# A change to a kernel

A Trainium2 kernel in raw Bass. Each change is traced through the code before it is run; then its result is given, and at the end why.

## The inputs

From the reference program:

~~~python
D_MODEL = 1024
BATCH = 1
SEQ = 256
DEPTH = 2
MEM_LEN = 256
N_EVEN = (DEPTH + 1) // 2
N_ODD = DEPTH // 2
MIX_WIDTH = D_MODEL
A_WIDTH = MIX_WIDTH // 2
A_CONV = 3
B_WIDTH = MIX_WIDTH - A_WIDTH
POOL_WINDOWS = (2, 4, 8, 16)
B_GROUP = B_WIDTH // len(POOL_WINDOWS)
IN_COLS = 3 * A_WIDTH + B_WIDTH
C_CONV = 31
XATTN_HEADS = 4
XATTN_HEAD_DIM = D_MODEL // XATTN_HEADS
D_FF = ((8 * D_MODEL // 3 + 255) // 256) * 256
N_EXPERTS = 8
TOP_K = 2
D_FF_EXPERT = 7 * D_MODEL // 2
EPS = 1e-6
HEAD_DIM = 64
ROPE_DIM = HEAD_DIM // 4
ROPE_THETA = 500000.0
NORM_EPS = 1e-6
NEG_INF = -1e30
FORCE_SCORE = 1e6
MOBA_HEADS = D_MODEL // (2 * HEAD_DIM)
MOBA_BLOCK = 256
MOBA_TOPK = 3
MOBA_QCHUNK = 32
DIFF_HEADS = D_MODEL // (4 * HEAD_DIM)
DIFF_VDIM = 2 * HEAD_DIM
DIFF_QCHUNK = 128
MOBA_W = MOBA_HEADS * HEAD_DIM
DIFF_QK_W = DIFF_HEADS * 2 * HEAD_DIM
DIFF_V_W = DIFF_HEADS * DIFF_VDIM
EVEN_IN = 3 * MOBA_W + 2 * DIFF_QK_W + DIFF_V_W
EVEN_MIX = MOBA_W + DIFF_V_W
def setup_inputs(seed=0):
    out = dict(first_inputs(seed))
    for name, value in second_inputs(seed + 1).items():
        if name != "x":
            out[name + "_2"] = value
    return out
def setup_inputs(seed=0):
    import zlib
    import numpy as np
    out = dict(_drawn_inputs(seed))
    spreads = {}
    factors = {'ev_pool_scale': 3.487,
     'od_ln_g': 2.895,
     'od_ln_b': 3.144,
     'xa_norm': 8.0,
     'xa_norm_mem': 3.671,
     'norm1_g_2': 8.0,
     'norm2_g_2': 4.464,
     'final_g_2': 8.281,
     'ev_lambda_2': 8.0,
     'ev_subln_g_2': 8.0,
     'od_cmp_pos_2': 5.312,
     'od_cmp_b1_2': 52.304,
     'od_cmp_b2_2': 64.0,
     'moe_bg_2': 8.0,
     'moe_be_2': 8.0}
    for name, (base, spread) in spreads.items():
        noise = np.random.default_rng([zlib.crc32(name.encode()), seed]).standard_normal(out[name].shape)
        drawn = base * np.exp(spread * noise) if base else spread * noise
        out[name] = jnp.asarray(drawn.astype(out[name].dtype))
    for name, factor in factors.items():
        out[name] = (out[name] * factor).astype(out[name].dtype)
    return out
~~~

## The kernel

This version passes the check below. Parts that the changes do not touch are left out, as marked.

~~~python
from contextlib import ExitStack
import concourse.bass as bass
import numpy as np
from concourse import mybir
F32 = mybir.dt.float32
I32 = mybir.dt.int32
BF16 = mybir.dt.bfloat16
ALU = mybir.AluOpType
ACT = mybir.ActivationFunctionType
AX = mybir.AxisListType
P = 128
T = 256
TC = T // P
D = 1024
KD = D // P
# ... lines 16 to 22 left out
E1, E1_FF = 8, 3584
# ... lines 24 to 27 left out
CMP_L, CMP_S, CMP_F = 32, 16, 256
NCMP = (T - CMP_L) // CMP_S + 1
# ... lines 30 to 33 left out
WBLK = 512
SLOT = KD * WBLK
HSTEP = 512
HC = HSTEP // P
CONST = {}
def _lay(**parts):
    at = 0
# ... lines 41 to 47 left out
TOP = 2
CAPS = [min(T, TOP * T // (i + 1) + 1 & ~1) for i in range(E1)]
# ... lines 50 to 52 left out
        at, n = CONST[name]
# ... lines 54 to 119 left out
        self.b, self.n, self.freed, self.before = b, n, freed, before
class Block:
    def __init__(self, slot, landed, loads):
        self.slot, self.landed, self.loads = slot, landed, loads
        self.release = None
class Stage:
    pass
def stacked_blocks_kernel(nc, A, consts_dram, counts_dram, slots_dram, out):
    with ExitStack() as ctx:
# ... lines 129 to 134 left out
        xn = sb("xn", [P, KD, T])
        memT = sb("memT", [P, KD, T])
        z = sb("z", [P, 16, T])
        kT = sb("kT", [P, KD, T])
        vtok = sb("vtok", [P, TC, D])
        sq = sb("sq", [P, KD, T])
# ... lines 141 to 164 left out
        order = sb("order", [1, E1], I32)
# ... lines 166 to 175 left out
        hid = att[:, 0:2 * HC * T].rearrange("p (n j t) -> p n j t", n=2, j=HC)
        sg = att[:, 8 * T:10 * T].rearrange("p (n t) -> p n t", n=2)
# ... lines 178 to 185 left out
        rows = sq.rearrange("p a t -> p (a t)")[:, 0:ROW_TILES * P].rearrange("p (n d) -> p n d", n=ROW_TILES)
        counts = kT[:, 0:4, :]
        pool_w = vtok.rearrange("p c d -> p (c d)")[:, 0:4 * P].rearrange("p (g d) -> p g d", g=4)
        memn = sq
        xn_tok = vtok
# ... lines 191 to 198 stand in the diff
        load_rank = kT[:, 7, 32:32 + E1]
        slot = kT[:, 7, 64:64 + TC * E1].rearrange("p (c e) -> p c e", c=TC)
        weight = kT[:, 7, 96:96 + TC * E1].rearrange("p (c e) -> p c e", c=TC)
        order_f = kT[:, 7, 128:128 + E1]
# ... lines 203 to 209 stand in the diff
            at, n = CONST[name]
            return const[:, at:at + n]
        def col(name, k, n=1):
            at = ROW_AT[name] + k
            return cols[:, at:at + n]
# ... lines 215 to 218 left out
        bank_full = [sem(f"bank_full{b}") for b in range(8)]
        bank_free = [sem(f"bank_free{b}") for b in range(8)]
        tokens_landed = sem("tokens_landed")
# ... lines 222 to 225 left out
        h_ready = sem("h_ready")
# ... lines 227 to 235 left out
        sg_ready = sem("sg_ready")
        hid_ready = sem("hid_ready")
        hid_used = sem("hid_used")
        ada_ready = sem("ada_ready")
# ... lines 240 to 251 left out
        xtok_ready = sem("xtok_ready")
        gather_ready = sem("gather_ready")
        gathered = sem("gathered")
        y_ready = sem("y_ready")
        scatter_ready = sem("scatter_ready")
# ... lines 257 to 269 left out
        tally = {}
        free_n = [0] * 8
        last_fill = [None] * 8
        def fill(b, freed=None):
            bank_n[b] += 1
            if freed is None:
                free_n[b] += 1
                freed = (bank_free[b], free_n[b])
            last_fill[b] = Fill(b, bank_n[b], freed, last_fill[b])
            return last_fill[b]
        turn_at = [0]
        def fill_turn(freed=None):
            turn_at[0] = (turn_at[0] + 1) % 4
            return fill(turn_at[0], freed)
        def count(sem, n):
            at = tally.get(sem.name, 0)
            tally[sem.name] = at + n
            return at
        def counted(sem):
            return tally.get(sem.name, 0)
        blocks = []
        slot_n = [0] * SLOTS
        def block(*loads):
            s = len(blocks) % SLOTS
            slot_n[s] += len(loads)
            b = Block(s, 16 * slot_n[s], loads)
            blocks.append(b)
            return b
# ... lines 298 to 301 left out
        def col_load(W, at, n=WBLK, to=0):
            src = W[:, at:at + n].rearrange("(k p) n -> p k n", p=P)
            return lambda b: (kblk(b)[:, :, to:to + n], src)
        def row_load(W, at, n=WBLK, to=0):
            src = W[at:at + n, :].rearrange("(k p) n -> p k n", p=P)
# ... lines 307 to 331 left out
        def norm(h_at, to_xn=True):
            st = Stage()
            st.h = h_at
            st.sq = count(sq_ready, 4)
            st.var = count(var_ready, 1)
            st.xn = count(xn_ready, KD) if to_xn else None
            st.fill = fill_turn((var_ready, st.var + 1))
# ... lines 339 to 347 stand in the diff
            n_sg = 0
            for s in range(n_steps):
                x = Stage()
# ... lines 351 to 379 stand in the diff
            count(sg_ready, n_sg), count(hid_used, n_steps)
            return st
        turn_fills = [fill_turn((h_ready, count(h_ready, 1) + 1)) for _ in range(8)]
        col_fills = [fill_turn((cols_ready, i + 1)) for i in range(2)]
# ... lines 384 to 432 left out
        def ffn_load(s, n):
            gu, at = A["ev_ffn_gu"][0], s * HSTEP
            return [col_load(gu, at, n)], [col_load(gu, D_FF + at, n)]
        def y_fills():
# ... lines 437 to 443 stand in the diff
        pw1 = Stage()
        pw1.units = []
        for i in range(4):
            b = block(col_load(A["od_pw1_w"][0], i * T, T), col_load(A["od_pw1_w"][0], D + i * T, T, T))
            fs = [fill_turn((glu_ready, 2 * i + 2)), fill_turn((sg_ready, count(sg_ready, 2) + 2))]
            pw1.units += [(b, u, fs[u]) for u in range(2)]
            b.release = (bank_full[fs[1].b], fs[1].n)
        pw1.sg = counted(sg_ready) - KD
# ... lines 452 to 454 left out
        conv.sq, conv.root = count(sq_ready, 4), count(var_ready, 1)
# ... lines 456 to 459 left out
        norm_moe = norm(cross1.out.end)
        route1 = Stage()
        route1.fill = fill_turn()
# ... lines 463 to 504 stand in the diff
            st = Stage()
            st.l = l
            st.norm = norm(h_at)
            st.route = Stage()
# ... lines 509 to 511 left out
            st.route.bfills = [fill_turn((comb_ready, count(comb_ready, 1) + 1)) for _ in range(E2 // 2)]
            def pair(W, s):
                return [(lambda e, j: lambda b: (kblk(b)[:, :, j * E2_FF:(j + 1) * E2_FF],
                                                 W[l, e].rearrange("(k p) n -> p k n", p=P)))(2 * s + j, j)
# ... lines 516 to 522 stand in the diff
            return st
        W2 = A["ev_w_in_2"][0]
        ev2 = Stage()
        ev2.norm = norm(counted(h_ready))
# ... lines 527 to 559 left out
        ev2.sq, ev2.root = count(sq_ready, 2), count(var_ready, DIFF_H)
# ... lines 561 to 571 left out
        b.release = (bank_full[fs[1].b], fs[1].n)
        od2.kc, od2.vc = Stage(), Stage()
        od2.kc.units, od2.vc.units = [(b, 0, fs[0])], [(b, 1, fs[1])]
# ... lines 575 to 635 left out
        for name, n, t in ROWS:
            src, r0 = vector_rows(name), ROW_AT[name] % P
# ... lines 638 to 661 left out
        block_ = ctx.enter_context(nc.Block())
        @block_.sync
        def _(sp):
# ... lines 665 to 685 stand in the diff
        @block_.gpsimd
        def _(pool):
            nc.gpsimd.memset(ones[:], 1.0).then_inc(ones_set, 1)
            nc.gpsimd.memset(zeros[:], 0.0).then_inc(ones_set, 1)
            n = 0
            for i in range(CONV_POOL):
# ... lines 692 to 697 left out
                for j in range(1, C_CONV):
# ... lines 699 to 702 left out
                    last = nc.gpsimd.tensor_tensor(y, y, conv_tmp[:, i, :], ALU.add)
                    last.then_inc(pool_step if j < C_CONV - 1 else conv_ready, 1)
# ... lines 705 to 708 left out
        def _(pe):
            def open_bank(f):
                if f.before is not None:
                    pe.wait_ge(*f.before.freed)
                return PSB[f.b]
            def landed(b):
                pe.wait_ge(slot_landed[b.slot], b.landed)
# ... lines 716 to 751 left out
            def pe_attention(st):
# ... lines 753 to 769 left out
                def values(j):
# ... lines 771 to 780 left out
                    if j.last:
                        mm.then_inc(bank_full[j.o_fill.b], 1)
# ... lines 783 to 797 left out
            def pe_cross(st, own_kv):
                pe_norm(st.norm)
                if own_kv:
                    pe_memory_kv(st.kv)
                pe_linear(st.q, xn, normed(st.norm))
# ... lines 803 to 809 stand in the diff
                    ps = open_bank(f)
# ... lines 811 to 817 stand in the diff
                landed(x.down)
                if weighted:
                    pe.wait_ge(hid_ready, st.hid + x.at + x.n)
                else:
                    for f in x.units:
                        pe.wait_ge(*f.freed)
                for j in range(x.n):
                    for m in range(KD):
                        mm = nc.tensor.matmul(PSB[st.y[m // 2].b][:, m % 2 * T:(m % 2 + 1) * T],
# ... lines 827 to 864 stand in the diff
                        for u, (u0, w) in enumerate(st.tiles):
                            mm = nc.tensor.matmul(ps[:, k % 2 * T:(k % 2 + 1) * T], y_slot[0:w, u, k * P:(k + 1) * P],
                                                  scatter[0:w, u, :], start=u == 0, stop=u == len(st.tiles) - 1)
                    mm.then_inc(bank_full[f.b], 1)
# ... lines 869 to 873 left out
            def close_y(st):
                for f in st.y:
                    nc.tensor.matmul(PSB[f.b], zeros[:, 0:P], zeros[:], start=False, stop=True,
                                     skip_group_check=True).then_inc(bank_full[f.b], 1)
            def ada_sums(adas):
                for a in adas:
                    pe.wait_ge(ada_ready, a.n + 1)
                    ps = open_bank(a.fill)
                    for j in range(WBLK // P):
                        mm = nc.tensor.matmul(ps[:, j:j + 1], ada_acc(a.i)[:, j * P:(j + 1) * P], ones[:, 0:1],
                                              start=True, stop=True)
                    mm.then_inc(bank_full[a.fill.b], 1)
            def pe_route(st, W, n, bias=None):
# ... lines 887 to 893 left out
                mm.then_inc(bank_full[st.fill.b], 1)
# ... lines 895 to 969 left out
            sums(conv.var, sq, lambda k: pe.wait_ge(sq_ready, conv.sq + k // 2 + 1) if k % 2 == 0 else None)
# ... lines 971 to 975 left out
            for i, f in enumerate(xtok_fills):
# ... lines 977 to 980 left out
                mm.then_inc(bank_full[f.b], 1)
# ... lines 982 to 989 left out
            mm.then_inc(bank_full[route1.sort_fill.b], 1)
            pe.wait_ge(sort_ready, 1)
            pe_spread(route1.bfills[:E1 // 2], weight)
# ... lines 993 to 1011 stand in the diff
            pe_linear(r[0], xn, normed(ev2.norm))
            pe_linear(r[1], xn, None)
            rotate(r[0], 0)
            pe_token_linear(ev2.va, xn)
# ... lines 1016 to 1023 left out
            nc.tensor.matmul(ps[:, 0:2], ones[0:1, :], lam[0:1, 6:8], start=True, stop=True)\
                .then_inc(bank_full[ev2.lam_fill.b], 1)
# ... lines 1026 to 1028 left out
            for i, f in enumerate(ev2.sub_fills):
                pe.wait_ge(sq_ready, ev2.sq + i // 2 + 1)
                ps = open_bank(f)
                nc.tensor.matmul(ps[:, 0:T], ones[:], sq[:, i, :], start=True, stop=True).then_inc(bank_full[f.b], 1)
# ... lines 1033 to 1108 left out
        def _(act):
            def full(f):
                act.wait_ge(bank_full[f.b], f.n)
                return PSB[f.b]
# ... lines 1113 to 1134 left out
            def act_attention(st):
                def exps(j):
                    act.wait_ge(score_ready, st.score + j.i + 1)
                    p = p_att[:, j.i % PBUF]
                    for c in range(TC):
                        ins = nc.scalar.activation(p[:, c, 0:j.W], p[:, c, 0:j.W], ACT.Exp,
                                                   bias=mx[:, j.i % PBUF, c:c + 1], accum_out=den[:, j.i % PBUF, c:c + 1])
                    ins.then_inc(exp_ready, 1)
# ... lines 1143 to 1149 left out
                def output(j):
                    if j.last:
                        ps = full(j.o_fill)
                        src, dst = j.evac
# ... lines 1154 to 1156 left out
                        nc.scalar.copy(dst, ps).then_inc(mix_ready, 1)
# ... lines 1158 to 1170 left out
            def act_cross(st, own_kv):
                normalise(st.norm)
                if own_kv:
# ... lines 1174 to 1188 stand in the diff
                    nc.scalar.copy(z[:, 2 * u:2 * u + 2, :], full(f).rearrange("p (c t) -> p c t", c=2))\
                        .then_inc(comb_ready, 1)
            def act_route(st, *parts):
                act.wait_ge(route_step, st.step + 1)
                for v in parts:
                    ins = nc.scalar.activation(v, v, ACT.Exp)
                ins.then_inc(route_step, 1)
# ... lines 1196 to 1200 left out
            act.dma_start(x_tok, A["x"][0].rearrange("(c p) d -> p c d", p=P)).then_inc(tokens_landed, 16)
            act.dma_start(const[:], consts_dram).then_inc(const_landed, 16)
            act.dma_start(m_tok, A["mem"][0].rearrange("(c p) d -> p c d", p=P)).then_inc(tokens_landed, 16)
            for dst, src in SMALL:
                act.dma_start(dst, src).then_inc(small_landed, 16)
            for i, f in enumerate(col_fills):
                full(f)
                for t in range(4 * i, min(4 * i + 4, ROW_TILES)):
                    n = ROW_FILL[t]
                    ins = nc.scalar.copy(cols[:, t * P:t * P + n], PSB[f.b][:, t % 4 * P:t % 4 * P + n])
                ins.then_inc(cols_ready, 1)
# ... lines 1212 to 1214 left out
            act.wait_ge(xn_ready, norm_ev.xn + KD)
            squares(norm_mem, memT)
            copy_units(ev_in, pairs(z))
            for i, f in enumerate(pool_fills):
                full(f)
                for g in range(2 * i, 2 * i + 2):
                    ins = nc.scalar.activation(mixed[:, 4 + g, :], PSB[f.b][:, g % 2 * T:(g % 2 + 1) * T], ACT.Identity,
                                               scale=col("ev_pool_scale", g))
                ins.then_inc(pooled_out, 1)
# ... lines 1224 to 1228 left out
            for i in range(4):
# ... lines 1230 to 1233 left out
                for c in range(2):
                    nc.scalar.activation(sg[:, c, :], PSB[f.b][:, c * T:(c + 1) * T], ACT.Sigmoid,
                                         bias=col("od_pw1_b", KD + 2 * i + c)).then_inc(sg_ready, 1)
# ... lines 1237 to 1248 left out
            act.dma_start(slot_const, slots_dram).then_inc(slots_landed, 16)
            act_route(route1, flat(0, TC, E1))
            for i, f in enumerate(xtok_fills):
# ... lines 1252 to 1265 stand in the diff
            nc.scalar.activation(lam[0:1, 4:6], lam[0:1, 2:4], ACT.Exp).then_inc(lam_step, 1)
            r = ev2.ropes
            copy_units(r[0], pairs(z))
# ... lines 1269 to 1285 left out
            for i, st in enumerate(od2.kv):
# ... lines 1287 to 1289 left out
                for b, c, f in st.vu:
                    nc.scalar.copy(vtok[:, c, i * KW:(i + 1) * KW], full(f)[:, 0:KW]).then_inc(proj_ready, 1)
# ... lines 1292 to 1294 left out
            for i, st in enumerate(od2.kv):
                for u, f in enumerate(st.dup_fills):
                    nc.scalar.copy(kT[:, 4 * i + 2 * u:4 * i + 2 * u + 2, :],
                                   full(f).rearrange("p (c t) -> p c t", c=2)).then_inc(dup_ready, 1)
# ... lines 1299 to 1321 left out
        def _(dve):
# ... lines 1323 to 1331 left out
            def full(f):
                dve.wait_ge(bank_full[f.b], f.n)
                return PSB[f.b]
# ... lines 1335 to 1387 left out
            def dve_attention(st):
                def scores(j):
# ... lines 1390 to 1393 left out
                    if j.mask is None:
                        ins = nc.vector.tensor_scalar(p, ps, j.scale, None, ALU.mult)
                    else:
                        ins = nc.vector.scalar_tensor_tensor(p, ps, j.scale, j.mask, ALU.mult, ALU.add)
                    ins.then_inc(bank_free[j.s_fill.b], 1)
# ... lines 1399 to 1402 left out
                def probs(j):
# ... lines 1404 to 1409 left out
                    for c in range(TC):
                        ins = nc.vector.tensor_scalar(p[:, c, :], p[:, c, :], d[:, c:c + 1], None, ALU.mult)
                    ins.then_inc(prob_ready, 1)
# ... lines 1413 to 1423 left out
            def dve_cross(st, own_kv):
                normalise(st.norm, vec("xa_norm", st.l * KD))
                if own_kv:
                    norm_memory(st.l)
# ... lines 1428 to 1434 stand in the diff
                    dve.wait_ge(*st.before)
# ... lines 1436 to 1451 stand in the diff
                    ins = nc.vector.scalar_tensor_tensor(scatter[0:w, u, :], z[0:w, E1 + st.i, :], token_no[0:w, u:u + 1],
                                                         z[0:w, st.i, :], ALU.is_equal, ALU.mult)
                ins.then_inc(scatter_ready, 1)
            def add_scattered(st):
                dve.wait_ge(h_ready, st.h)
                for i, f in enumerate(st.out):
                    hp = h[:, 2 * i:2 * i + 2, :]
                    nc.vector.tensor_tensor(hp, full(f).rearrange("p (c t) -> p c t", c=2), hp, ALU.add)\
                        .then_inc(h_ready, 1)
            def ada_columns(adas):
                for a in adas:
                    l, b = a.i // ADA_BLOCKS, a.i % ADA_BLOCKS
                    c0 = b * (WBLK // P)
                    nc.vector.tensor_tensor(mod[:, l].rearrange("p m k -> p (m k)")[:, c0:c0 + 4], full(a.fill)[:, 0:4],
                                            col("ada_b_2", l * 6 * KD + c0, 4), ALU.add)\
                        .then_inc(bank_free[a.fill.b], 1)
            def ada_sum(adas):
                for a in adas:
                    dve.wait_ge(slot_landed[a.block.slot], a.block.landed)
                    w, y = kblk(a.block), ada_acc(a.i)
                    chain(nc.vector.tensor_scalar(y, w[:, 0, :], cs[:, 0:1], None, ALU.mult))
                    for k in range(1, KD):
                        ins = nc.vector.scalar_tensor_tensor(y, w[:, k, :], cs[:, k:k + 1], y, ALU.mult, ALU.add)
                        if k < KD - 1:
                            chain(ins)
                    ins.then_inc(ada_ready, 1)
            def ada_step(x):
                ada_columns(x.ada)
                for a in x.ada:
                    freed(a.fill)
                ada_sum(x.ada_in)
# ... lines 1483 to 1504 left out
            def dve_route1(st):
                f = st.fill
                v = logit[:, :, 0:E1]
                nc.vector.tensor_copy(v, full(f)[:, 0:TC * E1].rearrange("p (c n) -> p c n", c=TC))\
                    .then_inc(bank_free[f.b], 1)
# ... lines 1510 to 1518 left out
                nc.vector.tensor_copy(kT[:, 7, 0:(TC + 1) * E1], full(f)[:, 0:(TC + 1) * E1]).then_inc(bank_free[f.b], 1)
# ... lines 1520 to 1528 left out
                nc.vector.tensor_copy(order[:], order_f[0:1, :]).then_inc(order_ready, 1)
                chain(nc.vector.scalar_tensor_tensor(slot_of, slot_of, 1.0, rank, ALU.add, ALU.mult))
                for src, dst in ((slot_of, slot), (comb[:, :, 0:E1], weight)):
                    for c in range(TC):
                        chain(nc.vector.tensor_tensor(prod, is_ith, src[:, c, :].unsqueeze(1).to_broadcast([P, E1, E1]),
                                                      ALU.mult))
# ... lines 1535 to 1541 stand in the diff
                src = full(f)[:, 0:TC * n].rearrange("p (c n) -> p c n", c=TC)
                gl, el = logit[:, :, 0:EG], logit[:, :, EG:n]
                nc.vector.tensor_copy(logit[:], src).then_inc(bank_free[f.b], 1)
                freed(f)
# ... lines 1546 to 1638 left out
            def convolve(chunks, j0, j1):
                for j in range(j0, j1):
                    for k in chunks:
# ... lines 1642 to 1644 left out
                        else:
                            after(tap[k])
                            ins = nc.vector.scalar_tensor_tensor(y, x, w, y, ALU.mult, ALU.add)
# ... lines 1648 to 1653 left out
            for i in range(4):
                f = pw1.units[2 * i][2]
                full(f)
                for c in range(2):
                    k = 2 * i + c
                    dve.wait_ge(sg_ready, pw1.sg + k + 1)
# ... lines 1660 to 1672 left out
            nc.vector.tensor_scalar(rstd, full(f)[:, 0:T], 1.0 / D, None, ALU.mult).then_inc(bank_free[f.b], 1)
# ... lines 1674 to 1682 left out
                                               ALU.mult, ALU.mult).then_inc(centred, 1)
            add_chunks([f for b, u, f in pw2.units], vec("od_pw2_b"), ALU.add)
            dve_cross(cross1, False)
# ... lines 1686 to 1707 stand in the diff
            prod = sq[0:1, 0, 0:2 * HD].rearrange("p (i d) -> p i d", i=2)
            chain(nc.vector.tensor_tensor(prod, lamrow[0:1, 0:4:2, :], lamrow[0:1, 1:4:2, :], ALU.mult))
            nc.vector.tensor_reduce(lam[0:1, 2:4], prod, AX.X, ALU.add).then_inc(lam_step, 1)
            dve.wait_ge(lam_step, 2)
            for i in range(2):
                last = step(nc.vector.tensor_tensor(lam[0:1, 6 + i:7 + i], lam[0:1, 5:6], lam[0:1, 4:5], ALU.subtract))
# ... lines 1714 to 1718 left out
            nc.vector.tensor_copy(lam[:, 0:2], full(f)[:, 0:2]).then_inc(bank_free[f.b], 1)
# ... lines 1720 to 1738 left out
            for i, pos in enumerate(("pos_k", "pos_v")):
                for o in range(2):
                    half, other = slice(o * HD, (o + 1) * HD), slice((1 - o) * HD, (2 - o) * HD)
                    step(nc.vector.memset(cmp_blk[i][other, :, o], 0.0))
                    for c in range(2):
                        src = z[half, 8 + 2 * i + c, :].rearrange("p (n b) -> p b n", b=CMP_S)
                        for a in range(2):
                            ls = slice(a * CMP_S, (a + 1) * CMP_S)
                            ins = nc.vector.tensor_tensor(
# ... lines 1748 to 1782 left out
~~~

## The check

Each version is built for the chip and then run in the instruction-level simulator with its race detector on. The run must end, and the outputs must be finite and agree with the reference within bounds. A version can fail by a data race, a semaphore race, a deadlock, NaN or inf, wrong values, a read of memory that it has not written, or a refusal by the build. The simulator fills memory that was never written with NaN and refuses most reads of bytes that still belong to an earlier tile. The race detector takes semaphore waits and drains, with what follows from them, as order. Queue order serves between TensorE's matmuls and transposes, except in the row-tile case below; on another engine it does not order a compute instruction's write after an earlier compute instruction's read, whatever the distance. It also counts as data races, when nothing orders them, two engines on one PSUM bank and 32-partition quadrant, reads included; two matmuls from different row tiles of one tiling mode into one bank and quadrant; and two Pool instructions in which different Q7 cores both read or both write the same 16 partitions, the cores being counted from each operand's start partition. A wait on an engine's compute instruction covers its earlier compute instructions. Most reads of SBUF or PSUM bytes last written under another tensor's name are refused, padding included.

## Change 1, to the kernel above

~~~diff
--- before.py
+++ after.py
@@ -191,8 +191,11 @@
         y_slot = memT.rearrange("p k t -> p (k t)").rearrange("p (u d) -> p u d", u=TC)
         slot_const = kT.rearrange("p k t -> p (k t)")[:, 0:SLOT_CONST]
         slot_no, earlier, token_no = (slot_const[:, 0:T], slot_const[:, T:T + P], slot_const[:, T + P:])
-        gather = kT[:, 2:4, :]
+        gather = (kT[:, 2:4, :],
+                  kT[:, 6, :].rearrange("p (c n) -> p c n", c=TC))
         scatter = kT[:, 4:6, :]
+        x_small = sq.rearrange("p k t -> p (k t)")[:, 2 * WBLK:2 * WBLK + KD * CAPS[E1 // 2]].rearrange(
+            "p (k n) -> p k n", k=KD)
         sort = kT[:, 6, :].rearrange("p (i e) -> p i e", e=E1)
         slot_of = kT[:, 7, 0:TC * E1].rearrange("p (c e) -> p c e", c=TC)
         n_tokens = kT[:, 7, TC * E1:TC * E1 + E1]
@@ -203,7 +206,7 @@
         def flat(i, g, n):
             return rt[:, i].rearrange("p c n -> p (c n)")[:, 0:g * n].rearrange("p (g n) -> p g n", g=g)
         def ada_acc(i):
-            return sq.rearrange("p k t -> p (k t)")[:, i % 4 * WBLK:(i % 4 + 1) * WBLK]
+            return sq.rearrange("p k t -> p (k t)")[:, i % 2 * WBLK:(i % 2 + 1) * WBLK]
         mixed = xn
         PSB = [ctx.enter_context(nc.psum_tensor(f"bank{b}", [P, 512], F32))[:] for b in range(8)]
         def con(name):
@@ -339,9 +342,21 @@
             return st
         ADA_BLOCKS = 6 * D // WBLK
         ada_made, ada_left = [0], []
-        def ffn_steps(n_hidden, gate_up, down, n_ada=0, after_first=None):
+        def ada_block():
+            a = Stage()
+            a.i = ada_made[0]
+            a.block = block(col_load(A["ada_w_2"][a.i // ADA_BLOCKS], a.i % ADA_BLOCKS * WBLK))
+            a.n = count(ada_ready, 1)
+            a.block.release = (ada_ready, a.n + 1)
+            ada_made[0] += 1
+            return a
+        def ada_turn(x, a, next_fill):
+            x.ada, x.ada_in = list(ada_left), [a] if a else []
+            for given in x.ada:
+                given.fill = next_fill()
+            ada_left[:] = x.ada_in
+        def ffn_steps(n_hidden, gate_up, down, n_ada=0):
             st = Stage()
-            st.width = T
             n_steps = -(-n_hidden // HSTEP)
             st.steps = []
             st.sg, st.used = counted(sg_ready), counted(hid_used)
@@ -351,29 +366,15 @@
                 x.n = min(HSTEP, n_hidden - s * HSTEP) // P
                 g, u = gate_up(s, x.n * P)
                 x.gate, x.up = block(*g), block(*u)
-                if s < n_ada:
-                    a = Stage()
-                    a.i = ada_made[0]
-                    a.block = block(col_load(A["ada_w_2"][a.i // ADA_BLOCKS], a.i % ADA_BLOCKS * WBLK))
-                    ada_made[0] += 1
+                a = ada_block() if s < n_ada else None
                 x.down = block(*down(s, x.n * P))
                 x.units = [fill_turn() for _ in range(x.n)]
                 x.at = n_sg
                 n_sg += x.n
-                if s == 0 and after_first is not None:
-                    after_first()
                 f = x.units[-1]
                 x.gate.release = x.up.release = (bank_full[f.b], f.n)
                 x.used = x.down.release = (hid_used, st.used + s + 1)
-                x.ada, x.ada_in = list(ada_left), []
-                for given in x.ada:
-                    given.fill = fill_turn()
-                ada_left.clear()
-                if s < n_ada:
-                    a.n = count(ada_ready, 1)
-                    a.block.release = (ada_ready, a.n + 1)
-                    x.ada_in.append(a)
-                    ada_left.append(a)
+                ada_turn(x, a, fill_turn)
                 st.steps.append(x)
             st.n_steps, st.n_units = n_steps, n_sg
             st.before = (hid_used, st.used) if st.used else None
@@ -437,7 +438,7 @@
             return [fill(4 + i, (h_ready, count(h_ready, 1) + 1)) for i in range(4)]
         ffn = ffn_steps(D_FF, ffn_load, lambda s, n: [row_load(A["ev_ffn_down"][0], s * HSTEP, n)],
                         n_ada=D_FF // HSTEP)
-        ffn.units = [f for x in ffn.steps for f in x.units]
+        ffn.units = [(f, T) for x in ffn.steps for f in x.units]
         ffn.y = y_fills()
         ffn.h = counted(h_ready)
         norm_od = norm(ffn.h)
@@ -463,42 +464,64 @@
         route1.n, route1.comb = count(route_ready, 1), counted(comb_ready)
         route1.step = count(route_step, 2)
         gu1, dn1 = A["od_moe_gu"][0], A["od_moe_down"][0]
-        moe1_first = len(blocks)
         def moe_col(at):
             return lambda b: lambda e: (kblk(b), gu1[e, :, at:at + WBLK].rearrange("(k p) n -> p k n", p=P))
         def moe_row(at):
             return lambda b: lambda e: (rblk(b), dn1[e, at:at + WBLK, :].rearrange("(k p) n -> p k n", p=P))
-        def four_fills(sem):
-            return [fill_turn((sem, count(sem, 1) + 1)) for _ in range(4)]
-        xtok_fills = four_fills(xtok_ready)
+        xtok_fills = [fill_turn((xtok_ready, count(xtok_ready, 1) + 1)) for _ in range(4)]
         route1.sort_fill = fill_turn()
         route1.bfills = [fill_turn((comb_ready, count(comb_ready, 1) + 1)) for _ in range(E1)]
-        moe1 = []
-        gather_fills = four_fills(gathered)
-        for i, cap in enumerate(CAPS):
-            prev = moe1[-1] if moe1 else None
+        pair_at = [0]
+        def fill_pair(freed=None):
+            pair_at[0] = 1 - pair_at[0]
+            return fill(pair_at[0], freed)
+        def four_fills(sem):
+            return [fill_pair((sem, count(sem, 1) + 1)) for _ in range(4)]
+        def sorted_expert(i, turn):
+            st = Stage()
+            st.i, st.turn, st.width = i, turn, CAPS[i]
+            st.x, st.take = (xn, x_small)[turn % 2], gather[turn % 2]
+            st.tiles = [(u * P, min(P, CAPS[i] - u * P)) for u in range(-(-CAPS[i] // P))]
+            return st
+        def add_fills(st):
+            st.h = counted(h_ready)
+            st.out = four_fills(h_ready)
+        N1 = E1_FF // HSTEP
+        moe1 = [sorted_expert((n // 2, E1 - 1 - n // 2)[n % 2], n) for n in range(E1)]
+        assert all(len(st.tiles) == 1 for st in moe1[1::2])
+        moe1_steps, moe1_blocks, moe1_hid = [], [], counted(hid_used)
+        for st in moe1[:2]:
+            st.gather = four_fills(gathered)
+        for pair in range(E1 // 2):
             first_block = len(blocks)
-            def scatter_fills(prev=prev):
-                if prev is not None:
-                    prev.h = counted(h_ready)
-                    prev.out = four_fills(h_ready)
-            st = ffn_steps(E1_FF, lambda s, n: ([moe_col(s * HSTEP)], [moe_col(E1_FF + s * HSTEP)]),
-                           lambda s, n: [moe_row(s * HSTEP)], after_first=scatter_fills,
-                           n_ada=min(E1_FF // HSTEP, 2 * ADA_BLOCKS - ada_made[0]))
-            st.i, st.width, st.gather, st.blocks = i, cap, gather_fills, (first_block, len(blocks))
-            st.tiles = [(u * P, min(P, cap - u * P)) for u in range(-(-cap // P))]
-            st.y = [fill(4 + n, (y_ready, count(y_ready, 1) + 1)) for n in range(2 * len(st.tiles))]
-            last, f = st.steps[-1], st.y[-1]
-            last.used = last.down.release = (bank_full[f.b], f.n)
-            tally[hid_used.name] -= 1
-            if prev is not None:
-                st.before = prev.steps[-1].used
-            gather_fills = four_fills(gathered) if i + 1 < E1 else None
-            moe1.append(st)
-        moe1_units = [f for st in moe1 for x in st.steps for f in x.units]
-        moe1[-1].h = counted(h_ready)
-        moe1[-1].out = four_fills(h_ready)
-        moe1_last = len(blocks)
+            for s in range(N1):
+                for st in moe1[2 * pair:2 * pair + 2]:
+                    x = Stage()
+                    x.st, x.n, x.first, x.last = st, HC, s == 0, s == N1 - 1
+                    x.gate, x.up = block(moe_col(s * HSTEP)), block(moe_col(E1_FF + s * HSTEP))
+                    a = ada_block() if st.turn % 2 == 0 and ada_made[0] < 2 * ADA_BLOCKS else None
+                    x.down = block(moe_row(s * HSTEP))
+                    x.gate.expert = x.up.expert = x.down.expert = st.turn % 2
+                    x.at = count(sg_ready, HC)
+                    x.units = [fill_pair() for _ in range(HC)]
+                    if x.last and st.turn + 2 < E1:
+                        moe1[st.turn + 2].gather = four_fills(gathered)
+                    ada_turn(x, a, fill_pair)
+                    if x.first:
+                        st.y = [fill((4, 2)[st.turn % 2] + n, (y_ready, count(y_ready, 1) + 1))
+                                for n in range(2 * len(st.tiles))]
+                        if pair:
+                            add_fills(moe1[st.turn - 2])
+                    f = x.units[-1]
+                    x.gate.release = x.up.release = (bank_full[f.b], f.n)
+                    f = st.y[-1]
+                    x.used = x.down.release = (bank_full[f.b], f.n) if x.last else (hid_used, count(hid_used, 1) + 1)
+                    moe1_steps.append(x)
+            moe1_blocks.append((first_block, len(blocks)))
+        for st in moe1[-2:]:
+            add_fills(st)
+        moe1_units = [(f, x.st.width) for x in moe1_steps for f in x.units]
+        moe1_first, moe1_last = moe1_blocks[0][0], moe1_blocks[-1][1]
         final1 = norm(counted(h_ready), False)
         count(h_ready, 4)
         def experts(l, h_at):
@@ -516,7 +539,7 @@
                         for j in range(2)]
             st.ffn = ffn_steps(E2 * E2_FF, lambda s, n: (pair(A["moe_w_gate_2"], s), pair(A["moe_w_up_2"], s)),
                                lambda s, n: [row_load(A["moe_w_down_2"][l].rearrange("e f d -> (e f) d"), s * HSTEP)])
-            st.ffn.units = [f for x in st.ffn.steps for f in x.units]
+            st.ffn.units = [(f, T) for x in st.ffn.steps for f in x.units]
             st.ffn.hid = count(hid_ready, len(st.ffn.units))
             st.ffn.y = y_fills()
             st.h = counted(h_ready)
@@ -665,21 +688,23 @@
             def free_slot(i):
                 if i >= SLOTS:
                     sp.wait_ge(*blocks[i - SLOTS].release)
-            def load(i, expert=None):
+            def load(i, experts_of_pair=None):
                 b = blocks[i]
                 for l in b.loads:
                     place = l(b)
-                    dst, src = place if isinstance(place, tuple) else place(expert)
+                    dst, src = place if isinstance(place, tuple) else place(experts_of_pair[b.expert])
                     sp.dma_start(dst, src).then_inc(slot_landed[b.slot], 16)
+            sp.wait_ge(tokens_landed, 32)
             for i in range(moe1_first):
                 free_slot(i)
                 load(i)
             sp.wait_ge(order_ready, 1)
-            for st in moe1:
-                expert = sp.value_load(order[0:1, st.i:st.i + 1], min_val=0, max_val=E1 - 1)
-                for i in range(*st.blocks):
+            for pair, its_blocks in enumerate(moe1_blocks):
+                experts_of_pair = [sp.value_load(order[0:1, st.i:st.i + 1], min_val=0, max_val=E1 - 1)
+                                   for st in moe1[2 * pair:2 * pair + 2]]
+                for i in range(*its_blocks):
                     free_slot(i)
-                    load(i, expert)
+                    load(i, experts_of_pair)
             for i in range(moe1_last, len(blocks)):
                 free_slot(i)
                 load(i)
@@ -803,7 +828,7 @@
                 pe.wait_ge(proj_ready, st.q.end)
                 pe_attention(st.att)
                 pe_linear(st.out, mixed, lambda k: pe.wait_ge(mix_ready, st.att.mix + k // 2 + 1))
-            def gate_up(x, w=T):
+            def gate_up(x, src=xn, w=T):
                 landed(x.gate)
                 landed(x.up)
                 for j, f in enumerate(x.units):
@@ -811,7 +836,7 @@
                     for half, b in ((0, x.gate), (1, x.up)):
                         for k in range(KD):
                             mm = nc.tensor.matmul(ps[:, half * T:half * T + w], kblk(b)[:, k, j * P:(j + 1) * P],
-                                                  xn[:, k, 0:w], start=k == 0, stop=k == KD - 1)
+                                                  src[:, k, 0:w], start=k == 0, stop=k == KD - 1)
                     mm.then_inc(bank_full[f.b], 1)
             def down(st, s, weighted):
                 x = st.steps[s]
@@ -827,38 +852,39 @@
                                               rblk(x.down)[:, j, m * P:(m + 1) * P], hid[:, s % 2, j, :],
                                               start=False, stop=False, skip_group_check=True)
                 mm.then_inc(hid_used, 1)
-            def slot_down(st, s):
-                x = st.steps[s]
+            def slot_down(n):
+                x = moe1_steps[n]
+                st = x.st
                 landed(x.down)
                 for f in x.units:
                     pe.wait_ge(*f.freed)
-                first, last = s == 0, s == st.n_steps - 1
-                if first:
+                if x.first:
                     for f in st.y:
                         open_bank(f)
                 for j in range(x.n):
+                    ends = x.last and j == x.n - 1
                     for u, (u0, w) in enumerate(st.tiles):
                         for half in range(2):
                             f = st.y[2 * u + half]
-                            mm = nc.tensor.matmul(PSB[f.b][0:w, :], hid[:, s % 2, j, u0:u0 + w],
+                            mm = nc.tensor.matmul(PSB[f.b][0:w, :], hid[:, n % 2, j, u0:u0 + w],
                                                   rblk(x.down)[:, j, half * 512:(half + 1) * 512],
-                                                  start=first and j == 0, stop=last and j == x.n - 1)
-                            if last and j == x.n - 1:
+                                                  start=x.first and j == 0, stop=ends)
+                            if ends:
                                 mm.then_inc(bank_full[f.b], 1)
-                if not last:
+                if not x.last:
                     mm.then_inc(hid_used, 1)
             def gather_tokens(st):
-                pe.wait_ge(gather_ready, st.i + 1)
+                pe.wait_ge(gather_ready, st.turn + 1)
                 for i, f in enumerate(st.gather):
                     ps = open_bank(f)
                     for k in range(2 * i, 2 * i + 2):
                         for c in range(TC):
                             mm = nc.tensor.matmul(ps[:, k % 2 * T:k % 2 * T + st.width], xn_tok[:, c, k * P:(k + 1) * P],
-                                                  gather[:, c, 0:st.width], start=c == 0, stop=c == TC - 1)
+                                                  st.take[:, c, 0:st.width], start=c == 0, stop=c == TC - 1)
                     mm.then_inc(bank_full[f.b], 1)
             def scatter_slots(st):
                 pe.wait_ge(*st.y[-1].freed)
-                pe.wait_ge(scatter_ready, st.i + 1)
+                pe.wait_ge(scatter_ready, st.turn + 1)
                 for i, f in enumerate(st.out):
                     ps = open_bank(f)
                     for k in range(2 * i, 2 * i + 2):
@@ -993,19 +1019,22 @@
             pe_spread(route1.bfills[E1 // 2:], slot)
             pe.wait_ge(xtok_ready, 4)
             gather_tokens(moe1[0])
-            for st in moe1:
-                pe.wait_ge(*st.gather[-1].freed)
-                for s, x in enumerate(st.steps):
-                    gate_up(x, st.width)
-                    if s == 0 and st.i:
-                        scatter_slots(moe1[st.i - 1])
-                    ada_sums(x.ada)
-                    if s == st.n_steps - 1 and st.i + 1 < E1:
-                        gather_tokens(moe1[st.i + 1])
-                    if s:
-                        slot_down(st, s - 1)
-                slot_down(st, st.n_steps - 1)
-            scatter_slots(moe1[-1])
+            gather_tokens(moe1[1])
+            for n, x in enumerate(moe1_steps):
+                st = x.st
+                if x.first:
+                    pe.wait_ge(*st.gather[-1].freed)
+                gate_up(x, st.x, st.width)
+                if x.last and st.turn + 2 < E1:
+                    gather_tokens(moe1[st.turn + 2])
+                ada_sums(x.ada)
+                if n:
+                    slot_down(n - 1)
+                if x.first and st.turn >= 2:
+                    scatter_slots(moe1[st.turn - 2])
+            slot_down(len(moe1_steps) - 1)
+            for st in moe1[-2:]:
+                scatter_slots(st)
             pe_norm(final1)
             pe_norm(ev2.norm)
             r = ev2.ropes
@@ -1174,15 +1203,16 @@
                     act_memory_kv(st.kv)
                 copy_units(st.q, pairs(z))
                 act_attention(st.att)
-            def act_gates(units, first=0, last=None, w=T):
+            def act_gates(units, first=0, last=None):
                 for i in range(first, len(units) if last is None else last):
-                    ps = full(units[i])
+                    f, w = units[i]
+                    ps = full(f)
                     if i >= 2:
-                        act.wait_ge(*units[i - 2].freed)
+                        act.wait_ge(*units[i - 2][0].freed)
                     nc.scalar.activation(sg[:, i % 2, 0:w], ps[:, 0:w], ACT.Silu).then_inc(sg_ready, 1)
             def act_gathered(st):
                 for i, f in enumerate(st.gather):
-                    nc.scalar.copy(xn[:, 2 * i:2 * i + 2, 0:st.width],
+                    nc.scalar.copy(st.x[:, 2 * i:2 * i + 2, 0:st.width],
                                    full(f).rearrange("p (c t) -> p c t", c=2)[:, :, 0:st.width]).then_inc(gathered, 1)
             def act_spread(st):
                 for u, f in enumerate(st.bfills):
@@ -1252,14 +1282,24 @@
                 nc.scalar.copy(xn_tok[:, i // 2, i % 2 * 512:(i % 2 + 1) * 512], full(f)).then_inc(xtok_ready, 1)
             act_spread(route1)
             act_gathered(moe1[0])
-            for st in moe1:
-                act_gates(moe1_units, st.i * st.n_units, (st.i + 1) * st.n_units, st.width)
-                if st.i + 1 < E1:
-                    act_gathered(moe1[st.i + 1])
+            act_gathered(moe1[1])
+            def act_y(st):
+                if st.turn:
+                    full(moe1[st.turn - 1].out[-1])
                 for u, (u0, w) in enumerate(st.tiles):
                     for half in range(2):
                         nc.scalar.copy(y_slot[0:w, u, half * 512:(half + 1) * 512], full(st.y[2 * u + half])[0:w, :])\
                             .then_inc(y_ready, 1)
+            for n, x in enumerate(moe1_steps):
+                st = x.st
+                act_gates(moe1_units, n * HC, (n + 1) * HC)
+                if x.last and st.turn + 2 < E1:
+                    act_gathered(moe1[st.turn + 2])
+                if x.last and st.turn % 2:
+                    act_y(moe1[st.turn - 1])
+                if x.first and st.turn >= 2 and st.turn % 2 == 0:
+                    act_y(moe1[st.turn - 1])
+            act_y(moe1[-1])
             normalise(final1)
             normalise(ev2.norm)
             act.wait_ge(lam_step, 1)
@@ -1428,7 +1468,7 @@
                 dve_attention(st.att)
                 add_units(st.out)
             def gated(st, s, expert=None):
-                x, w = st.steps[s], st.width
+                x = st.steps[s]
                 if s >= 2:
                     dve.wait_ge(*st.steps[s - 2].used)
                 elif st.before is not None:
@@ -1436,16 +1476,27 @@
                 for j, f in enumerate(x.units):
                     ps = full(f)
                     dve.wait_ge(sg_ready, st.sg + x.at + j + 1)
-                    hj = hid[:, s % 2, j, 0:w]
-                    nc.vector.tensor_tensor(hj, sg[:, (x.at + j) % 2, 0:w], ps[:, T:T + w], ALU.mult)\
+                    hj = hid[:, s % 2, j, :]
+                    nc.vector.tensor_tensor(hj, sg[:, (x.at + j) % 2, :], ps[:, T:2 * T], ALU.mult)\
                         .then_inc(bank_free[f.b], 1)
                     if expert is not None:
                         freed(f)
                         nc.vector.tensor_tensor(hj, hj, expert(s, j), ALU.mult).then_inc(hid_ready, 1)
-            def take_slots(i):
+            def gated_slots(n):
+                x, w = moe1_steps[n], moe1_steps[n].st.width
+                if n >= 2:
+                    dve.wait_ge(*moe1_steps[n - 2].used)
+                else:
+                    dve.wait_ge(hid_used, moe1_hid)
+                for j, f in enumerate(x.units):
+                    ps = full(f)
+                    dve.wait_ge(sg_ready, x.at + j + 1)
+                    nc.vector.tensor_tensor(hid[:, n % 2, j, 0:w], sg[:, j % 2, 0:w], ps[:, T:T + w], ALU.mult)\
+                        .then_inc(bank_free[f.b], 1)
+            def take_slots(st):
                 for c in range(TC):
-                    ins = nc.vector.tensor_scalar(gather[:, c, 0:CAPS[i]], slot_no[:, 0:CAPS[i]], slot[:, c, i:i + 1],
-                                                  None, ALU.is_equal)
+                    ins = nc.vector.tensor_scalar(st.take[:, c, 0:st.width], slot_no[:, 0:st.width],
+                                                  slot[:, c, st.i:st.i + 1], None, ALU.is_equal)
                 ins.then_inc(gather_ready, 1)
             def weigh_slots(st):
                 for u, (u0, w) in enumerate(st.tiles):
@@ -1535,7 +1586,8 @@
                         chain(nc.vector.tensor_reduce(dst[:, c, :], prod, AX.X, ALU.add))
                 nc.vector.tensor_scalar(slot, slot, -1.0, None, ALU.add).then_inc(sort_ready, 1)
                 dve.wait_ge(sort_ready, 1)
-                take_slots(0)
+                take_slots(moe1[0])
+                take_slots(moe1[1])
             def dve_route2(st):
                 f = st.fill
                 n = EG + E2
@@ -1686,22 +1738,27 @@
             normalise(norm_moe, vec("od_norm_moe"))
             dve_route1(route1)
             dve.wait_ge(comb_ready, route1.comb + E1)
-            for st in moe1:
-                gated(st, 0)
-                if st.i:
-                    add_scattered(moe1[st.i - 1])
-                weigh_slots(st)
-                if st.i + 1 < E1:
-                    take_slots(st.i + 1)
-                ada_step(st.steps[0])
-                for s in range(1, st.n_steps):
-                    gated(st, s)
-                    ada_step(st.steps[s])
+            for n, x in enumerate(moe1_steps):
+                st = x.st
+                gated_slots(n)
+                if x.first and st.turn % 2 == 0:
+                    if st.turn:
+                        add_scattered(moe1[st.turn - 2])
+                        weigh_slots(moe1[st.turn - 1])
+                elif x.first:
+                    if st.turn >= 2:
+                        add_scattered(moe1[st.turn - 2])
+                    weigh_slots(moe1[st.turn - 1])
+                    for after_next in moe1[st.turn + 1:st.turn + 3]:
+                        take_slots(after_next)
+                ada_step(x)
             for l in range(2):
                 for w, name in enumerate(("norm1_g_2", "norm2_g_2")):
                     last = step(nc.vector.scalar_tensor_tensor(scol[:, l, w, :], mod[:, l, 1 + 3 * w, :], 1.0,
                                                                col(name, l * KD, KD), ALU.add, ALU.mult))
             after(last)
+            add_scattered(moe1[-2])
+            weigh_slots(moe1[-1])
             add_scattered(moe1[-1])
             normalise(final1, vec("final_norm"), to=h)
             normalise(ev2.norm, lambda k: scol[:, 0, 0, k:k + 1], lambda k: mod[:, 0, 0, k:k + 1])
~~~

### Trace

1. Hunks in order.
- Aliases: `gather` becomes two areas (kT rows 2–3, and row 6, which also holds `sort`). `x_small` is new in `sq`. `ada_acc` rotates over 2 places, not 4.
- `ada_block` and `ada_turn` are factored out; `ffn_steps` loses `width` and `after_first`.
- `ffn.units` become (fill, width) pairs.
- The expert plan: experts in pairs, steps interleaved, `fill_pair` on banks 0 and 1, y on banks 4.. (even turn) or 2, 3 (odd turn), `hid_used` counted per step.
- SP: a wait on `tokens_landed` and two order registers per pair.
- PE: `gate_up` takes a source; `slot_down`, gather, scatter and the main loop are reworked.
- ACT: `act_gates` pairs, `act_gathered` to `st.x`, `act_y`.
- DVE: `gated_slots`, `take_slots(st)`, a new loop and tail.

2. Shapes. CAPS = 256, 256, 170, 128, 102, 86, 74, 64. Turns 0..7 take experts 0, 7, 1, 6, 2, 5, 3, 4. Odd turns have widths 64, 74, 86, 102, all one tile, so the assert holds. `x_small` covers sq elements 1024 to 1024+8·102 = 1840 of 2048; `ada_acc` covers 0 to 1023. The second `gather` has two runs of 128, enough for 102. No overlap.

3. Does `take_slots(moe1[1])` overwrite `sort` while it is in use? DVE's own uses precede `then_inc(sort_ready, 1)` and `dve.wait_ge(sort_ready, 1)`, and a wait on an engine's compute instruction covers its earlier compute instructions. Other readers of row 6 would be in lines left out. Nothing printed conflicts.

4. `ada_acc` with two places: is place i%2 rewritten before PE read block i-2? `ada_step` runs `ada_columns(x.ada)` first, waiting for the bank of block i-1, and TensorE matmuls complete in program order (the Trainium skill's TensorE page), so block i-2 has been read. Closed.

5. SP: `sp.wait_ge(tokens_landed, 32)` needs the ACT queue's two token DMAs of 16 each, issued before ACT waits on anything printed. All 32 are needed, so both have landed. Closed.

6. hid and `hid_used`: step n writes parity n%2 after `moe1_steps[n - 2].used`. `slot_down(n-2)` runs in PE step n-1, ahead of what step n needs. Six of seven steps per expert add one `hid_used`; the seventh uses the full count of y[-1]. The counts agree with PE's increments.

7. y and `y_slot`: act_y(0) runs at n=13, after PE's slot_down(12) in step 13. act_y(1) at n=14 first waits for `moe1[0].out[-1]`, so scatter(0) has read `y_slot`. y(3) on banks 2, 3 waits for act_y(1). Counts of `y_ready` follow turn order on both sides. `scatter` is rewritten for turn 1 only after add_scattered(0) saw all four out banks full. Closed as far as each is reached.

8. Gather reuse: gather_tokens(2) follows gate_up(12) on PE, and ACT's copy into `xn` waits for those banks, so the reads of `xn` are over. take_slots for turns 2 and 3 runs at n=1 after units of step 1 were full, which follows both first gathers. Closed.

9. Banks 0 and 1: does the fill order match PE order? The plan per step: 4 units, gather fills if last, `ada_turn(x, a, fill_pair)`, then `add_fills(moe1[st.turn - 2])` if first. PE: gate_up, gather_tokens, `ada_sums(x.ada)`, slot_down, `scatter_slots`. They match.

10. With only two banks, who frees each before its next opening? `open_bank` waits for `f.before.freed`. Units are freed by `gated_slots`; an ada fill by `bank_free` from `ada_columns`; out fills by `h_ready` from `add_scattered`. In `add_scattered`, DVE waits for each out bank to be full.

11. Which steps have ada fills? ADA_BLOCKS = 6·1024/512 = 12, 24 in all. D_FF = 2816 gives `D_FF // HSTEP` = 5 made in the ffn. Even-turn steps make one each while `ada_made[0] < 24`: pair 0 makes i=5..11; at n=14 (turn 2, first) i=12 is made. `ada_left` passes it to the next step, so at n=15 (turn 3, first) `x.ada` holds block 12. Odd-turn steps are thus the ones with ada fills.

12. Step n=14, `x.ada` empty: the preceding odd step n=13 consumed block 11 and left nothing. Fills: 4 units, then out(0) of four. The units are freed by gated_slots(14); DVE then runs add_scattered(0), which frees out banks one by one. It completes. DVE's `ada_step` then makes the sum for block 12.

13. Step n=15. Say the units end on bank 1-b. Then the ada fill takes b, out[0] of turn 1 takes 1-b, out[1] takes b, out[2] 1-b, out[3] b. PE: gate_up(15); `ada_sums` waits for `ada_ready`, given by DVE in step 14, fills b; slot_down(14); scatter_slots(moe1[1]): its waits on y_ready and scatter_ready are met by act_y(1) and weigh(1) of step 14. out[0] opens once unit 3 is freed. out[1] opens b only when the ada fill is freed, by `bank_free` from `ada_columns`.

14. DVE in step 15: gated_slots(15), then `elif x.first: if st.turn >= 2: add_scattered(moe1[st.turn - 2])`, then weigh_slots, take_slots, and only then `ada_step(x)`. add_scattered(1) adds out[0], then waits in `full(out[1])` for PE.

15. Can anything else satisfy PE's wait? The target is the ada fill's own number in `free_n[b]`; increments for the units of step 15 carry smaller numbers, and later ones need PE to move on. `ada_columns` is called only inside `ada_step`. So PE waits for DVE's ada_columns, and DVE waits for PE's out[1]: a cycle.

16. The former order escaped this: scatter fills were made by `after_first` ahead of ada fills, PE ran scatter before `ada_sums`, DVE add_scattered before ada_step, over four banks. The new PE order put ada_sums ahead of scatter while DVE kept ada_step last.

17. Weighing. The other accesses close on printed lines. The cycle at n=15 depends on no timing: fixed queue orders and fixed counts lead to it on every schedule, before any output is finished. Forecast: PE and DVE stop for ever in the first step of turn 3.

Verdict before the run: it deadlocks (chance of passing: 4 in 100).

### Result

The version deadlocked.

~~~text
DeadlockException: Deadlock detected!
simulate(): machine quiescent with 39 timeline(s) still parked — deadlock:
  core 0 I-12892: parked on SemWait { wait: SyncWait { sync_type: semaphore, id: 108, ant_name: Some("bank_full1"), wait_mode: sem_ge_imm, wait_value: Some(81), wait_reg: None }, receive_overhead_ns: 4 }
  core 0 I-15744: parked on SemWait { wait: SyncWait { sync_type: semaphore, id: 107, ant_name: Some("bank_full0"), wait_mode: sem_ge_imm, wait_value: Some(80), wait_reg: None }, receive_overhead_ns: 7 }
  core 0 I-18341: parked on SemWait { wait: SyncWait { sync_type: semaphore, id: 96, ant_name: Some("barrier_Pool_Activation_PE_DVE_SP_gather"), wait_mode: sem_ge_imm, wait_value: Some(4), wait_reg: None }, receive_overhead_ns: 8 }
  core 0 I-18400: parked on SemWait { wait: SyncWait { sync_type: semaphore, id: 140, ant_name: Some("hid_used"), wait_mode: sem_ge_imm, wait_value: Some(20), wait_reg: None }, receive_overhead_ns: 0 }
[cut]
~~~

## Trying a fix

Steps 13 to 15 found this: counted fills give DVE likely `bank_full0` 80 (out[1]) and ACT `bank_full1` 81 (step 16); `hid_used` 20 is `slot_down(15)`. PE's line is cut. DVE must take ada columns before `add_scattered`, as PE and the plan order them, in turn 5 too.

~~~diff
--- before.py
+++ after.py
@@ -1742,4 +1742,5 @@
                 st = x.st
                 gated_slots(n)
+                ada_step(x)
                 if x.first and st.turn % 2 == 0:
                     if st.turn:
@@ -1752,5 +1753,4 @@
                     for after_next in moe1[st.turn + 1:st.turn + 3]:
                         take_slots(after_next)
-                ada_step(x)
             for l in range(2):
                 for w, name in enumerate(("norm1_g_2", "norm2_g_2")):
~~~

DVE now empties the ada bank before it waits for the out banks, so PE can open out[1]. At n=14 `ada_sum` waits for a load; the slot it needs is released by DVE's own `ada_sum` at n=12, and the loads ahead of it on SP need only `gate_up(12)`, `slot_down(11)` or earlier work, all ahead of `scatter_slots` on PE, so no new cycle appears. Accumulator reuse keeps its order. The remaining risk is a second fault in later turns, or in left-out lines, that the stop hid. Chance of passing: 82 in 100.

The patched version passed the check.

The pass confirms that DVE's late `ada_step` closed the cycle. "DVE must take ada columns before `add_scattered`" holds for this plan and this order on PE: scatter fills planned and opened ahead of the ada fill would also break the cycle. The patch cures the fault, though only `ada_columns` had to move; scatter work now waits behind `ada_sum` and its load. The paired experts stay. The patched version was not run on a chip.

## Why change 1 failed

The rule is in the code: `open_bank` waits for `f.before.freed`, so fills that share a bank have to be opened by PE and freed by their consumers in one order. Before the change the plan, PE and DVE agreed: `after_first` made the scatter fills ahead of the ada fills, PE ran `scatter_slots` before `ada_sums`, and DVE `add_scattered` before `ada_step`. A chip would hang too (not run): the Trainium skill's page "Debugging Trainium Hangs" names unsatisfiable semaphore waits as a cause.

The trace in hindsight. The forecast was right, by the true cause; steps 13 to 15 decided it.

Step 4 is partly false: "`ada_step` runs `ada_columns(x.ada)` first, waiting for the bank of block i-1". In the expert loop the step that sums block i has `x.ada` empty, as step 12 itself says of n=14; block i-1's columns are taken in the step before. The place is still safe, as DVE waited for that bank earlier still.

Step 10 leaves out the gather fills, which ACT frees through `gathered`; the verdict does not turn on them. Steps 3 and 5 rest partly on left-out lines. The patched version's pass supports the closed doubts about `hid`, `y_slot`, the gathers and the aliases in the simulator, since those lines are the same.

To carry over. When fills of several kinds are drawn from one rotation of banks, compare the order in which TensorE opens them with the order in which each engine frees them, at every step where two or more kinds that one engine frees occur together.
